# A change to a kernel

A Trainium2 kernel in raw Bass. Each change is traced through the code before it is run; then its result is given, and at the end why.

## The inputs

From the reference program:

~~~python
D_MODEL = 1024
BATCH = 1
SEQ = 512
DEPTH = 1
CHUNK = 64
Q_BLOCK = 128
GLA_HEADS = 4
GLA_DK = 128
GLA_DV = 256
GLA_RANK = 16
GLA_TAU = 16.0
GLA_QK = GLA_HEADS * GLA_DK
GLA_V = GLA_HEADS * GLA_DV
FOX_HEADS = 8
FOX_HD = 128
FOX_W = FOX_HEADS * FOX_HD
N_EXPERTS = 32
TOP_K = 4
D_FF = 1024
SWIGLU_LIMIT = 7.0
SWIGLU_ALPHA = 1.702
MOE_BLOCK = 128
LN_EPS = 1e-5
DEEPNORM_ALPHA = (2 * DEPTH) ** 0.25
DEEPNORM_BETA = (8 * DEPTH) ** -0.25
IN_SPLITS = (GLA_QK, GLA_QK, GLA_V, GLA_RANK, GLA_V, FOX_W, FOX_W, FOX_W, FOX_HEADS, D_MODEL, D_MODEL)
IN_COLS = sum(IN_SPLITS)
kernel_name = "gla_fox_gated_hybrid_moe_deepnorm"
_drawn_inputs = setup_inputs
def setup_inputs(seed: int = 0) -> dict:
    key = jax.random.key(seed)
    ks = jax.random.split(key, 24)
    L, D, E = DEPTH, D_MODEL, N_EXPERTS
    nrm = lambda k, shape: jax.random.normal(k, shape, jnp.float32)
    col_scale = np.ones((IN_COLS,), np.float32)
    off = 2 * GLA_QK
    col_scale[off:off + GLA_V] = DEEPNORM_BETA
    off = 2 * GLA_QK + GLA_V + GLA_RANK + GLA_V + 2 * FOX_W
    col_scale[off:off + FOX_W] = DEEPNORM_BETA
    w_in = nrm(ks[1], (L, D, IN_COLS)) * (D ** -0.5) * jnp.asarray(col_scale)
    return {
        "x": nrm(ks[0], (BATCH, SEQ, D)),
        "ln_in_g": 1.0 + 0.02 * nrm(ks[2], (D,)),
        "ln_in_b": 0.02 * nrm(ks[3], (D,)),
        "w_in": w_in,
        "w_gla_gate_up": nrm(ks[4], (L, GLA_RANK, GLA_QK)) * (GLA_RANK ** -0.5),
        "b_gla_gate": 1.0 + 0.5 * nrm(ks[5], (L, GLA_QK)),
        "g_gla_norm": 1.0 + 0.02 * nrm(ks[6], (L, GLA_DV)),
        "b_forget": 4.0 + 0.5 * nrm(ks[7], (L, FOX_HEADS)),
        "w_gla_proj": nrm(ks[8], (L, GLA_V, D)) * (GLA_V ** -0.5) * DEEPNORM_BETA,
        "w_fox_proj": nrm(ks[9], (L, FOX_W, D)) * (FOX_W ** -0.5) * DEEPNORM_BETA,
        "w_out": nrm(ks[10], (L, D, D)) * (D ** -0.5) * DEEPNORM_BETA,
        "ln_mix_g": 1.0 + 0.02 * nrm(ks[11], (L, D)),
        "ln_mix_b": 0.02 * nrm(ks[12], (L, D)),
        "w_router": nrm(ks[13], (L, D, E)) * (D ** -0.5),
        "b_router": 0.01 * nrm(ks[14], (L, E)),
        "w_gate_up": nrm(ks[15], (L, E, D, 2 * D_FF)) * (D ** -0.5) * DEEPNORM_BETA,
        "b_gate_up": 0.02 * nrm(ks[16], (L, E, 2 * D_FF)),
        "w_down": nrm(ks[17], (L, E, D_FF, D)) * (D_FF ** -0.5) * DEEPNORM_BETA,
        "b_down": 0.02 * nrm(ks[18], (L, E, D)),
        "ln_ffn_g": 1.0 + 0.02 * nrm(ks[19], (L, D)),
        "ln_ffn_b": 0.02 * nrm(ks[20], (L, D)),
    }
def setup_inputs(seed=0):
    import zlib
    import numpy as np
    out = dict(_drawn_inputs(seed))
    spreads = {}
    factors = {'w_gla_gate_up': 4.491,
     'g_gla_norm': 29.232,
     'b_forget': 57.112,
     'b_router': 6.92,
     'b_gate_up': 8.0,
     'b_down': 6.319,
     'ln_ffn_g': 8.042,
     'ln_ffn_b': 8.362,
     'w_fox_proj': 3.687}
    for name, (base, spread) in spreads.items():
        noise = np.random.default_rng([zlib.crc32(name.encode()), seed]).standard_normal(out[name].shape)
        drawn = base * np.exp(spread * noise) if base else spread * noise
        out[name] = __import__('jax').numpy.asarray(drawn.astype(out[name].dtype))
    for name, factor in factors.items():
        out[name] = (out[name] * factor).astype(out[name].dtype)
    return out
~~~

## The kernel

This version passes the check below. Parts that the changes do not touch are left out, as marked.

~~~python
import numpy as np
import concourse.bass as bass
from concourse import mybir
ALU = mybir.AluOpType
ACT = mybir.ActivationFunctionType
F32 = mybir.dt.float32
F32R = mybir.dt.float32r
BF16 = mybir.dt.bfloat16
I32 = mybir.dt.int32
U32 = mybir.dt.uint32
AX_X = mybir.AxisListType.X
P = 128
D = 1024
T = 512
TT = T // P
KT = D // P
# ... lines 17 to 22 left out
E = 32
# ... lines 24 to 29 left out
OVMAX = 16
# ... lines 31 to 42 left out
RAW, SPL = 4, 3
XRAW, XSPL = 6, 4
HK = KT // 2
# ... lines 46 to 57 left out
NCD = len(DENSE)
# ... lines 59 to 67 left out
GUC, DNC = KT, 4
STEPC = GUC + DNC
# ... lines 70 to 78 left out
        self.engine, self.sem, self.start, self.used = engine, sem, start, 0
# ... lines 80 to 88 left out
def build(nc, a, out):
    base = -(-nc.sbuf_base // 128) * 128
    def at(name, kb, shape, dtype=F32):
        return nc.alloc_sbuf_tensor_at(name, shape, dtype, offset=base + int(kb * 1024))
# ... lines 93 to 134 left out
    h2 = at("h2", 80, [P, TT, D])
    lnmix_g = at("lnmix_g", 160, [P, D])
    lnmix_b = at("lnmix_b", 164, [P, D])
    h2T = at("h2T", 128, [P, KT, T])
# ... lines 139 to 144 left out
    ovflag = at("ovflag", 106, [3 * E, 1])
# ... lines 146 to 164 left out
    bd = at("bd", 108, [P, D])
    row_t = at("row_t", 108, [P, D])
# ... lines 167 to 173 stand in the diff
    wlo2 = at("wlo2", 112, [P, CE], F32R)
    slots = at("slots", 124, [P, TT, P], F32R)
    slots1 = at("slots1", 126, [P, TT, P], F32R)
    xT1_hi = at("xT1_hi", 176, [P, KT, P], F32R)
    xT1_lo = at("xT1_lo", 120, [P, KT, P], F32R)
    pre = at("pre", 144, [P, 2, CE])
    xg = at("xg", 144, [P, D])
    xT_hi = at("xT_hi", 148, [P, KT, P], F32R)
    xT_lo = at("xT_lo", 152, [P, KT, P], F32R)
    gate_t = at("gate_t", 156, [P, FF])
    up_t = at("up_t", 160, [P, FF])
    act_t = at("act_t", 164, [P, FF])
    aT_hi = at("aT_hi", 168, [P, KT, P], F32R)
# ... lines 187 to 192 stand in the diff
    incl = at("incl", 193, [P, P])
    strict = at("strict", 193.5, [P, P])
# ... lines 195 to 198 left out
    w_rt = at("w_rt", 197.5, [P, KT, E])
    sm_raw = at("sm_raw", 198.5, [P, KT, RANK + FH])
    sm_hi = at("sm_hi", 199.25, [P, KT, RANK + FH], F32R)
    sm_lo = at("sm_lo", 200, [P, KT, RANK + FH], F32R)
# ... lines 203 to 233 left out
    queue = vec(4, 2)
# ... lines 235 to 241 left out
    psA = nc.alloc_psum_tensor("psA", [P, 4, 512], F32)
    psX = nc.alloc_psum_tensor("psX", [P, 4, 512], F32)
    psD, psT = psX[:, 0:2, :], psX[:, 2:4, :]
    h_dram = nc.dram_tensor("h_dram", [T, D], F32, kind="Internal").ap()
    h2_dram = nc.dram_tensor("h2_dram", [T, D], F32, kind="Internal").ap()
    list_dram = nc.dram_tensor("list_dram", [P * LE, 2], F32, kind="Internal").ap()
    acc_dram = nc.dram_tensor("acc_dram", [T, D], F32, kind="Internal").ap()
    bgu_dram = nc.dram_tensor("bgu_dram", [2, E * 2 * FF], F32R, kind="Internal").ap()
    bgu_rows = bgu_dram.rearrange("s (e c) -> s e c", e=E)
    S = nc.alloc_semaphore
# ... lines 252 to 259 left out
    bias_out = S("bias_out")
    h_norm, h_turned, hT_hi_s, hT_lo_s, h_out, h_back = (
# ... lines 262 to 270 stand in the diff
    ds_done, st_ready, go_done, otok_ready, go_turned, gla_out = (
        S("ds_done"), S("st_ready"), S("go_done"), S("otok_ready"), S("go_turned"), S("gla_out"))
# ... lines 273 to 281 left out
    pre_in = [S(f"pre_in{n}") for n in range(2)]
# ... lines 283 to 292 stand in the diff
    bd_in, gt_done, gT_ready = S("bd_in"), S("gt_done"), S("gT_ready")
# ... lines 294 to 299 left out
    gu_done, up_ev = S("gu_done"), S("up_ev")
    gate_min, silu_done, act_ready = S("gate_min"), S("silu_done"), S("act_ready")
    aturn_done, aT_hi_s, aT_lo_s = S("aturn_done"), S("aT_hi_s"), S("aT_lo_s")
# ... lines 303 to 308 stand in the diff
    none_left, match_seq = S("none_left"), S("match_seq")
# ... lines 310 to 318 left out
    def bcast(vector, n=D):
# ... lines 320 to 338 left out
    def tile_no(i, c):
        return STEPC * (i - 1) + GUC + c
    def down_used(i):
# ... lines 342 to 347 stand in the diff
        ss = c % XSPL
        return (whi[:, ss, :], wlo[:, ss, :]) if ss < SPL else (whi2[:], wlo2[:])
# ... lines 350 to 357 left out
    def logits_at(t):
        return psA[:, 2, 0:E] if t == TT - 1 else psX[:, 1, t * E:(t + 1) * E]
# ... lines 360 to 362 left out
    def _(sp):
        def load_x(t):
            sp.dma_start(xt[:, t, :], x_tiles[t]).then_inc(x_in[t], 16)
        def load_params():
# ... lines 367 to 378 left out
            sp.dma_start(bias_raw[:], a["b_gate_up"][0].rearrange("e (q c) -> (e q) c", c=512)).then_inc(bias_in, 16)
# ... lines 380 to 439 left out
        sp.wait_ge(y_out, 16 * (E - 2))
        finish(0)
        sp.wait_ge(routed, 1)
# ... lines 443 to 456 left out
    def _(pool):
# ... lines 458 to 541 left out
        def gather(tables, turned):
# ... lines 543 to 548 left out
            pool.sem_inc(gathers, 1)
            g.indirect_dma_start(xg[:], None, h2_dram, bass.IndirectOffsetOnAxis(ap=gidx[:, 0:1], axis=0),
                                 bounds_check=token_bound, oob_is_err=False).then_inc(xg_in, 16)
        def scatter(i):
            pool.wait_ge(y_ready, i + 1)
            if isinstance(i, int) and i == 0:
                pool.wait_ge(acc_out, 16 * TT)
            else:
                pool.wait_ge(y_out, 16 * i)
            pool.sem_inc(scatters, 1)
            g.indirect_dma_start(acc_dram, bass.IndirectOffsetOnAxis(ap=didx[:, 0:1], axis=0), y_t[:], None,
                                 bounds_check=token_bound, oob_is_err=False, compute_op=ALU.add).then_inc(y_out, 16)
# ... lines 561 to 566 stand in the diff
            g.dma_start(bd[32 * r:32 * (r + 1), :], a["b_down"][0]).then_inc(bd_in, 16)
        for t in range(TT):
# ... lines 569 to 572 left out
        pool.wait_ge(gu_done, 1)
        load_bgu(1)
        gather(3, 2)
        list_tile(2)
        list_tile(3)
# ... lines 578 to 584 stand in the diff
            pool.wait_ge(ridx_ready, 1)
            pool.wait_ge(stage_ready, TT + t + 1)
            pool.wait_ge(y_out, 16 * (i - 1))
            g.indirect_dma_start(acc_dram, bass.IndirectOffsetOnAxis(ap=ridx[:, t:t + 1], axis=0), h2[:, t, :], None,
                                 bounds_check=token_bound, oob_is_err=False, compute_op=ALU.add).then_inc(bias_added, 16)
# ... lines 590 to 602 stand in the diff
            body(i, False)
        body(E - 2, False)
        pool.wait_ge(y_out, 16 * (E - 2))
# ... lines 606 to 620 left out
        with pool.If(count > 0):
# ... lines 622 to 624 left out
            pool.wait_ge(y_out, 16 * (E - 1))
            pool.sem_inc(scatters, 1)
            g.indirect_dma_start(acc_dram, bass.IndirectOffsetOnAxis(ap=ridx[:, 1:2], axis=0), y_t[:], None,
                                 bounds_check=token_bound, oob_is_err=False).then_inc(y_out, 16)
            with pool.Fori(0, count) as j:
                e = pool.value_load(ovtab[0:1, bass.ds(j, 1)], min_val=0, max_val=E - 1)
                gather(E + 4 + j, E + j)
                load_bgu(e)
# ... lines 633 to 637 left out
        pool.sem_inc(scatters, 1)
# ... lines 639 to 641 left out
    def _(act):
        s_ = nc.scalar
# ... lines 644 to 646 left out
        def dense_hi(c):
# ... lines 648 to 650 left out
            s_.copy(whi[:, c % SPL, :], raw[:, c % RAW, :]).then_inc(hi_ready, 1)
# ... lines 652 to 660 left out
        def x_root(t):
# ... lines 662 to 664 left out
            s_.activation(rstd[:, t:t + 1], asq[:, t:t + 1], ACT.Sqrt, bias=eps_c, scale=1.0 / D).then_inc(std_ready, 1)
        def h_hi(t):
            act.wait_ge(h_turned, t + 2)
            ps = psX[:, 2 * (t % 2):2 * (t % 2) + 2, :].rearrange("p b (k c) -> p (b k) c", k=4)
            s_.copy(hT_hi[:, :, t * P:(t + 1) * P], ps).then_inc(hT_hi_s, 1)
# ... lines 670 to 673 left out
        def row_stats(n, row, chain):
# ... lines 675 to 678 left out
            s_.activation(lstd[:, n:n + 1], lsum[:, 2 * n + 1:2 * n + 2], ACT.Sqrt, bias=eps_f,
                          scale=1.0 / D).then_inc(std_ready, 1)
        def final_stats(t, loaded, chain):
# ... lines 682 to 686 left out
            s_.activation(rstd[:, t:t + 1], asq[:, t:t + 1], ACT.Sqrt, bias=eps_f, scale=1.0 / D).then_inc(std_ready, 1)
# ... lines 688 to 694 left out
        s_.copy(lnin_g[:], psA[:, 0:2, :].rearrange("p b c -> p (b c)")).then_inc(lnin_ready, 1)
        h_hi_half(1)
        dense_hi(1)
        s_.copy(lnin_b[:], psA[:, 2:4, :].rearrange("p b c -> p (b c)")).then_inc(lnin_ready, 1)
# ... lines 699 to 707 left out
        s_.copy(sm_hi[:], sm_raw[:]).then_inc(small_hi, 1)
        act.wait_ge(bias_in, 16)
        s_.copy(bias_hi[:], bias_raw[:]).then_inc(small_hi, 1)
        def evacuate(c, half):
# ... lines 712 to 716 left out
            if kind in BY_TOKEN:
                if kind == "gv" and half == 0:
                    act.wait_ge(h_out, 16 * TT)
                for t in (2 * half, 2 * half + 1):
                    src = psA[:, t, :]
                    pair = j // 2
                    if kind == "fv":
                        ins = s_.copy(fv[:, 4 * pair:4 * pair + 4, t, :], src.rearrange("p (h c) -> p h c", h=4))
                    else:
                        ins = s_.copy({"gk": gk, "gv": gv}[kind][:, t, 512 * pair:512 * (pair + 1)], src)
                    if t % 2 == 0:
                        ins.then_inc(act_half, 1)
            else:
                i = 2 * j + half
                src = psA[:, bank, :]
# ... lines 732 to 737 left out
                elif kind == "fk":
                    ins = s_.copy(fqk[j % 2][:, 1, half, :], src)
# ... lines 740 to 744 left out
        def log_sigmoid_tail(dst, src):
            seq.link(s_.activation(dst, src, ACT.Abs))
            seq.link(s_.activation(dst, dst, ACT.Exp, scale=-1.0))
# ... lines 748 to 763 stand in the diff
                s_.copy(la_hi[:], la[:]).then_inc(la_ready, 1)
            if s in (8, 9):
# ... lines 766 to 774 left out
            if s == 11:
                act.wait_ge(tot_done, 2)
                s_.copy(decay.rearrange("p h (t j) -> p (h t) j", j=2),
# ... lines 778 to 792 left out
            if s == FSLOT:
                act.wait_ge(f_done, 1)
                s_.copy(fcum, psX[:, 0, 0:TT * FH].rearrange("p (t h) -> p t h", t=TT)).then_inc(f_evac, 1)
# ... lines 796 to 799 left out
            if 2 <= q < ATT_SLOTS + 2:
                for b, (h, t) in enumerate(attention_tiles(q - 2)):
                    act.wait_ge(at_out, 2 * (q - 2) + b + 1)
                    s_.copy(foxT[:, h, t * P:(t + 1) * P], psX[:, 2 + b, 0:P]).then_inc(at_evac, 1)
# ... lines 804 to 809 left out
            if 1 <= q < ATT_SLOTS + 1:
                for b, (h, t) in enumerate(attention_tiles(q - 1)):
                    act.wait_ge(at_turn, 2 * (q - 1) + b + 1)
                    n = P * (t + 1)
                    s_.copy(probsT[:, b, 0:n], psX[:, 2 + b, 0:n]).then_inc(at_probT, 1)
            if GRS0 <= s < GRS0 + 4:
# ... lines 816 to 819 left out
                s_.copy(gr_hi[:, pair, :], gr[:, pair, :]).then_inc(gr_hi_s, 1)
# ... lines 821 to 828 left out
        for u in range(4):
            pair = slice(2 * u, 2 * u + 2)
            s_.copy(hT_hi[:, pair, :], foxT[:, pair, :]).then_inc(fox_hi, 1)
        for c in range(NPROJ + 2, NCD):
            dense_hi(c)
        def mix_high(i):
            act.wait_ge(dve_half, 2 * (NCD - NPROJ) - KT + i + 1)
            s_.copy(mix_hi[:, i, :], mix[:, i, :]).then_inc(mix_hi_s, 1)
        for i in range(4):
            mix_high(i)
        for j in range(4):
            raw_wait(act, NCD + j)
            act.wait_ge(half_done, 2 * (NCD - SPL + j // 2 + 1))
            s_.copy(wo_high(j), raw[:, (NCD + j) % RAW, :]).then_inc(wo_hi_s, 1)
# ... lines 843 to 847 left out
        def tile_hi(slot, uses, n, c):
# ... lines 849 to 851 left out
            else:
                act.wait_ge(tile_used, n - XSPL + 1)
            s_.copy(xsplit(c)[0], xraw(slot)).then_inc(hi_ready, 1)
        def pre_hi(n):
# ... lines 856 to 860 left out
            s_.copy(xsplit(n)[0], pre[:, n, :]).then_inc(hi_ready, 1)
        def step_hi(i, c):
            tile_hi(tile_slot(c), tile_uses(i, c), tile_no(i, c), c)
        def h2_turned_out(t):
            for half in range(2):
                act.wait_ge(h2_turned, 2 * t + half + 1)
                ps = psX[:, 2 + half, :].rearrange("p (k c) -> p k c", k=4)
                s_.copy(h2T[:, 4 * half:4 * half + 4, t * P:(t + 1) * P], ps).then_inc(h2T_evac, 1)
        def logits_out(t):
# ... lines 870 to 872 left out
            s_.copy(logitsT[:], psX[:, 0, 0:P]).then_inc(lg_out, 1)
# ... lines 874 to 895 left out
        def turned_hi(done, count, dst, sem):
            act.wait_ge(done, count)
            ps = psT.rearrange("p b (k c) -> p (b k) c", k=4)
            s_.copy(dst[:], ps).then_inc(sem, 1)
# ... lines 900 to 905 stand in the diff
            s_.activation(y_t[:], psD.rearrange("p b c -> p (b c)"), ACT.Copy,
                          scale=queue[:, 0, 1:2]).then_inc(y_ready, 1)
        def y_evac(i, free, src=psD):
            act.wait_ge(tile_used, down_used(i))
# ... lines 910 to 914 left out
        s_.copy(xT_hi[:], psA[:, 0:2, :].rearrange("p b (k c) -> p (b k) c", k=4)).then_inc(xT_hi_s, 1)
# ... lines 916 to 918 left out
        s_.copy(gT[:], psX[:, 2, 0:P]).then_inc(gT_ready, 1)
        step_hi(1, 0)
        turned_hi(xt_done, 2, xT1_hi, xT_hi_s)
# ... lines 922 to 927 left out
        for c in range(XSPL + 3, STEPC):
# ... lines 929 to 934 stand in the diff
        turned_hi(aturn_done, 2, aT_hi, aT_hi_s)
# ... lines 936 to 940 left out
        def body(i):
            second = isinstance(i, int) and i == 2
            for c in range(XSPL, STEPC):
# ... lines 944 to 947 left out
                if second and c == 9:
# ... lines 949 to 954 stand in the diff
            turned_hi(aturn_done, i + 1, aT_hi, aT_hi_s)
# ... lines 956 to 958 left out
        for c in range(XSPL, STEPC):
# ... lines 960 to 966 left out
        turned_hi(aturn_done, E, xT_hi, aT_hi_s)
# ... lines 968 to 975 left out
        act.wait_ge(tile_used, down_used(E - 1))
        row_stats(1, psA[:, 0:2, :].rearrange("p b c -> p (b c)"), fin)
        act.wait_ge(last_ready, 2)
        act.wait_ge(y_out, 16 * (E - 1))
        s_.copy(y_t[:], psA[:, 0:2, :].rearrange("p b c -> p (b c)")).then_inc(y_ready, 1)
        act.wait_ge(routed, 1)
        count = act.value_load(ovtab[0:1, 2 * OVMAX:2 * OVMAX + 1], min_val=0, max_val=OVMAX)
        with act.If(count > 0):
            with act.Fori(0, count) as j:
                turned_hi(xt_done, E + 1 + j, xT_hi, xT_hi_s)
                for c in range(GUC):
                    tile_hi(c % XRAW, NMAIN // XRAW + BODY_USES * j + c // XRAW + 1, NMAIN + STEPC * j + c, c)
                silu(E + j)
                for c in range(GUC, STEPC):
                    tile_hi(c % XRAW, NMAIN // XRAW + BODY_USES * j + c // XRAW + 1, NMAIN + STEPC * j + c, c)
# ... lines 991 to 995 left out
    def _(dve):
# ... lines 997 to 1011 left out
        def h_lo(t):
            dve.wait_ge(hT_hi_s, t + 2)
            ps = psX[:, 2 * (t % 2):2 * (t % 2) + 2, :].rearrange("p b (k c) -> p (b k) c", k=4)
            cols = slice(t * P, (t + 1) * P)
            v.tensor_tensor(hT_lo[:, :, cols], ps, hT_hi[:, :, cols].bitcast(F32), ALU.subtract).then_inc(hT_lo_s, 1)
# ... lines 1017 to 1019 left out
        def first_apply():
# ... lines 1021 to 1023 left out
            for half in range(2):
                row = xt[:, 0, 512 * half:512 * (half + 1)]
                seq.link(v.scalar_tensor_tensor(row, row, mv[:, 0, 0:1], psA[:, half, :], ALU.subtract, ALU.mult))
                v.scalar_tensor_tensor(row, row, rstd[:, 0:1], psA[:, 2 + half, :], ALU.mult, ALU.add).then_inc(h_norm, 1)
# ... lines 1028 to 1066 left out
        def hook(s):
            if s == 5:
                dve.wait_ge(la_ln, 1)
                v.scalar_tensor_tensor(la[:], psX[:], 0.0, la[:], ALU.min, ALU.subtract).then_inc(la_ready, 1)
            if s == 6:
                dve.wait_ge(la_ready, 2)
                v.tensor_tensor(la_lo[:], la[:], la_hi[:].bitcast(F32), ALU.subtract).then_inc(la_ready, 1)
# ... lines 1074 to 1079 left out
            if s == 10:
                dve.wait_ge(fl_evac, 1)
# ... lines 1082 to 1184 left out
        def pre_lo(n):
            dve.wait_ge(hi_ready, NCD + n + 1)
            hi, lo = xsplit(n)
            v.tensor_tensor(lo, pre[:, n, :], hi.bitcast(F32), ALU.subtract).then_inc(lo_ready, 1)
# ... lines 1189 to 1194 left out
        def mix_half(t, half):
            cols = slice(512 * half, 512 * (half + 1))
# ... lines 1197 to 1201 left out
        def mix_norm(t):
# ... lines 1203 to 1208 left out
            for half in range(2):
                cols = slice(512 * half, 512 * (half + 1))
# ... lines 1211 to 1219 left out
        def choose(t):
# ... lines 1221 to 1230 left out
            v.tensor_reduce(member[:, t, :], hot[:, t].rearrange("p k e -> p e k"), AX_X, ALU.add).then_inc(mem_ready, 1)
            dve.wait_ge(mem_ready, t + 1)
# ... lines 1233 to 1244 left out
        def place(t):
            seq.join()
            dve.wait_ge(pos_done, t + 1)
            seq.link(v.tensor_tensor(posm[:, t, 0:E], posb[:, t, :], psX[:, 1, P + t * E:P + (t + 1) * E], ALU.add))
            v.tensor_scalar(slots[:, t, :], iota[:, 0:P], posm[:, t, 0:1], None, ALU.is_equal).then_inc(placed, 1)
# ... lines 1250 to 1258 left out
        def tile_lo(slot, n, c):
            dve.wait_ge(hi_ready, NCD + n + 1)
            hi, lo = xsplit(c)
            v.tensor_tensor(lo, xraw(slot), hi.bitcast(F32), ALU.subtract).then_inc(lo_ready, 1)
# ... lines 1263 to 1287 left out
        slot_rows(slice(1, 2), iota[:, 0:P], slots1)
# ... lines 1289 to 1292 left out
        v.tensor_tensor(xT_lo[:], psA[:, 0:2, :].rearrange("p b (k c) -> p (b k) c", k=4), xT_hi[:].bitcast(F32),
# ... lines 1294 to 1299 left out
        v.tensor_copy(gate_s[:], gate_s[:]).then_inc(vals_ready, 1)
# ... lines 1301 to 1305 left out
        def take_table(x, chain):
            dve.wait_ge(tab_done, x + 1)
            chain.mark(v.tensor_reduce(queue[:, 3, 1:2], psD[:, 0, 2:4], AX_X, ALU.add))
            if isinstance(x, int) and x <= 1:
# ... lines 1310 to 1313 left out
            dve.wait_ge(xg_in, 16 * (x - 1))
# ... lines 1315 to 1317 left out
        def turned_lo(hi_sem, count, hi, lo, sem):
            dve.wait_ge(hi_sem, count)
            ps = psT.rearrange("p b (k c) -> p (b k) c", k=4)
            v.tensor_tensor(lo[:], ps, hi[:].bitcast(F32), ALU.subtract).then_inc(sem, 1)
# ... lines 1322 to 1328 stand in the diff
                            -LIMIT, ALU.min, ALU.max).then_inc(up_ev, 1)
        def swiglu_out(i):
            dve.wait_ge(silu_done, i + 1)
            dve.wait_ge(up_ev, i + 1)
# ... lines 1333 to 1336 left out
        slot_rows(slice(2, 3), iota[:, 0:P], slots)
# ... lines 1338 to 1343 left out
        ins.then_inc(counts_in, 1)
        step_lo(1, 0)
        turned_lo(xT_hi_s, 2, xT1_hi, xT1_lo, xT_lo_s)
        shift_queue(seq)
        step_lo(1, 1)
        swiglu_in(0)
# ... lines 1350 to 1357 left out
        def body(i, chain):
            first = isinstance(i, int) and i == 1
            if first:
                slot_rows(bass.ds(i + 2, 1), iota[:, 0:P], slots)
            step_lo(i, XSPL)
            if first:
                turned_lo(aT_hi_s, 1, aT_hi, aT_lo, aT_lo_s)
# ... lines 1365 to 1377 stand in the diff
                                    ALU.mult).then_inc(ovhot_ready, 1)
            if not first:
                dve.wait_ge(y_out, 16 * (i - 1))
                chain.mark(v.tensor_copy(didx[:], lrows[:, bass.ds(i - 1, 1)]))
                chain.mark(v.tensor_copy(queue[:, 0, 1:2], ltab[:, bass.ds(i - 1, 1), 1]))
                dve.wait_ge(xg_in, 16 * (i + 1))
                chain.join()
                v.tensor_copy(gidx[:], lrows[:, bass.ds(i + 2, 1)]).then_inc(tab_ready, 1)
# ... lines 1386 to 1392 stand in the diff
            swiglu_in(i)
            turned_lo(xT_hi_s, i + 2, xT_hi, xT_lo, xT_lo_s)
# ... lines 1395 to 1415 left out
        dve.wait_ge(y_out, 16 * (E - 2))
# ... lines 1417 to 1420 left out
        step_lo(E - 1, STEPC - 3)
# ... lines 1422 to 1436 left out
        def final_norm(base, fin):
            for t in range(TT):
# ... lines 1439 to 1441 left out
                fin.link(v.scalar_tensor_tensor(row, row, anmean[:, t:t + 1], lnffn_g[:], ALU.add, ALU.mult))
                v.scalar_tensor_tensor(row, row, rstd[:, t:t + 1], lnffn_b[:], ALU.mult, ALU.add).then_inc(fin_ready, 1)
        def row_norm(n, src, row, fin):
            dve.wait_ge(std_ready, 3 * TT + n + 1)
            fin.link(v.reciprocal(lstd[:, n:n + 1], lstd[:, n:n + 1]))
            fin.link(v.scalar_tensor_tensor(row, src, lmean[:, n:n + 1], lnffn_g[:], ALU.add, ALU.mult))
# ... lines 1448 to 1455 left out
        row_norm(1, psA[:, 0:2, :].rearrange("p b c -> p (b c)"), up_t[:], fin)
        start = seq.used
        count = dve.value_load(ovtab[0:1, 2 * OVMAX:2 * OVMAX + 1], min_val=0, max_val=OVMAX)
        with dve.If(count > 0):
            with dve.Fori(0, count) as j:
                chain = Steps(dve, dve_seq, start + (DVE_OV_LINKS + 1) * j)
                e = dve.value_load(ovtab[0:1, bass.ds(j, 1)], min_val=0, max_val=E - 1)
                first = dve.value_load(ovtab[0:1, bass.ds(j + OVMAX, 1)], min_val=P, max_val=3 * P)
                dve.wait_ge(y_out, 16 * (E + j))
                slot_rows(bass.ds(e, 1), iota[:, bass.ds(first, P)], slots)
# ... lines 1466 to 1469 left out
                v.tensor_scalar(gidx[:], psD[:, 0, 0:1], BIG, None, ALU.add).then_inc(tab_ready, 1)
# ... lines 1471 to 1477 stand in the diff
                turned_lo(aT_hi_s, E + 1 + j, aT_hi, aT_lo, aT_lo_s)
                dve.wait_ge(y_out, 16 * (E + j + 1))
                ov_used = chain.used
            dve.sem_inc(over_done, 1)
# ... lines 1482 to 1484 left out
    def _(pe):
        mm = nc.tensor.matmul
        def passes(dst, stat, mov, first, last):
            (sh, sl), (mh, ml) = stat, mov
            mm(dst, sh, mh, start=first, stop=False)
            mm(dst, sh, ml, start=False, stop=False)
            return mm(dst, sl, mh, start=False, stop=last)
        def turn(dst, src, done):
            for k in range(KT):
# ... lines 1494 to 1502 left out
        for b in range(4):
            row = slice(32 * b, 32 * b + 1)
            ins = mm(psA[:, b, :], ones[row, :], ln_rows[row, :], start=True, stop=True)
# ... lines 1506 to 1537 left out
        def chunk_half(c, half):
# ... lines 1539 to 1553 left out
            hiv = whi[:, ss, :].rearrange("p (k c) -> p k c", k=KT)
            lov = wlo[:, ss, :].rearrange("p (k c) -> p k c", k=KT)
# ... lines 1556 to 1560 left out
            else:
                dst = psA[:, bank, :]
                col = slice(half * P, (half + 1) * P)
                for k in range(KT):
                    ins = passes(dst, (hiv[:, k, col], lov[:, k, col]), (moving[0][:, k, :], moving[1][:, k, :]),
                                 k == 0, k == KT - 1)
            ins.then_inc(half_done, 1)
        def hook(s):
            if s == 3:
                pe.wait_ge(small_hi, 1)
                pe.wait_ge(small_lo, 1)
# ... lines 1572 to 1592 stand in the diff
                    mm(psX[:, t, :], suffix[:], la_hi[:, t, :], start=True, stop=False)
                    mm(psX[:, t, :], suffix[:], la_lo[:, t, :], start=False, stop=True).then_inc(suf_done, 1)
# ... lines 1595 to 1604 left out
            if GLA0 <= s < GLA0 + 3 * GH:
                h, part = divmod(s - GLA0, 3)
                if part == 0:
# ... lines 1608 to 1613 left out
                    for n in range(NCH):
                        rows = slice(CHUNK * (n % 2), CHUNK * (n % 2 + 1))
# ... lines 1616 to 1619 left out
                if part == 1:
                    pe.wait_ge(st_ready, h + 1)
                    for n in range(NCH):
                        rows = slice(CHUNK * (n % 2), CHUNK * (n % 2 + 1))
# ... lines 1624 to 1719 left out
        def turn_h2(t, half):
# ... lines 1721 to 1723 left out
            for k in range(4):
                cols = slice((4 * half + k) * P, (4 * half + k + 1) * P)
# ... lines 1726 to 1737 left out
        def turn_logits(t):
# ... lines 1739 to 1741 left out
            elif t >= 1:
                pe.wait_ge(mem_ready, t)
            if 1 <= t < TT - 1:
                pe.wait_ge(placed, t)
# ... lines 1746 to 1748 left out
        def positions(t):
            pe.wait_ge(mem_ready, t + 1)
# ... lines 1751 to 1753 left out
            mm(dst, strict[:], member[:, t, :], start=t == 0, stop=True).then_inc(pos_done, 1)
        def pick(t):
            pe.wait_ge(placed, t + 1)
            if t == 0:
                pe.wait_ge(wo_evac, 2 * (TT - 1))
            for k in range(KT):
                ins = mm(psA[:, k // 4, (k % 4) * P:(k % 4 + 1) * P], h2[:, t, k * P:(k + 1) * P],
                         slots[:, t, :].bitcast(F32), start=t == 0 and k % 4 == 0, stop=t == TT - 1 and k % 4 == 3,
                         skip_group_check=True)
# ... lines 1763 to 1766 left out
        for t in range(TT):
            if t >= 2:
                pe.wait_ge(wo_evac, 2 * (t - 1))
            for j in range(4):
                hi = wo_high(j).rearrange("p (k c) -> p k c", k=HK)
                lo = raw_lo[:, (NCD + j) % RAW, :].rearrange("p (k c) -> p k c", k=HK)
# ... lines 1773 to 1810 left out
        def table(x, e):
            if isinstance(x, int) and x == 0:
                pe.wait_ge(vals_ready, 1)
# ... lines 1814 to 1816 left out
            src = slots1 if isinstance(x, int) and x == 1 else slots
# ... lines 1818 to 1820 left out
        def overflow_counts():
# ... lines 1822 to 1840 stand in the diff
            for b in range(4):
                if after_first and b == 2:
                    pe.wait_ge(up_ev, 1)
                cols = slice(b * 512, (b + 1) * 512)
                ins = passes(psA[:, b, :], (parts[0][:, c, :], parts[1][:, c, :]), (hi[:, cols], lo[:, cols]), c == 0,
                             False)
            ins.then_inc(tile_used, 1)
        def first_tile():
            tile_ready(0)
            hi, lo = xsplit(0)
            pe.wait_ge(xT_hi_s, 1)
            for b in (2, 3, 0, 1):
                if b == 0:
                    pe.wait_ge(xT_lo_s, 1)
                cols = slice(b * 512, (b + 1) * 512)
                mm(psA[:, b, :], xT_hi[:, 0, :], hi[:, cols], start=True, stop=False)
                mm(psA[:, b, :], xT_hi[:, 0, :], lo[:, cols], start=False, stop=False)
            for b in range(4):
                ins = mm(psA[:, b, :], xT_lo[:, 0, :], hi[:, b * 512:(b + 1) * 512], start=False, stop=False)
            ins.then_inc(tile_used, 1)
        def gate_up_bias(i):
            pe.wait_ge(bgu_in, 32 * (i + 1))
            for b in range(4):
                rows = slice(32 * b, 32 * b + 2)
                ins = mm(psA[:, b, :], ones_r[rows, :], bgu[rows, :], start=False, stop=True)
            ins.then_inc(gu_done, 1)
        def down(n, c, q, dst=psD, parts=(aT_hi, aT_lo), opened=False):
            tile_ready(n)
            hi, lo = xsplit(c)
            for kk in range(2):
                k = 2 * q + kk
                for b in range(2):
                    cols = slice(kk * D + b * 512, kk * D + (b + 1) * 512)
                    ins = passes(dst[:, b, :], (parts[0][:, k, :], parts[1][:, k, :]), (hi[:, cols], lo[:, cols]),
                                 k == 0 and not opened, k == KT - 1)
            ins.then_inc(tile_used, 1)
        def gate_bias(half):
            for t in range(TT):
                rows = slice(E * t, E * (t + 1))
                mm(psX[:, t, :], gT[rows, :], bd[rows, 512 * half:512 * (half + 1)], start=True,
                   stop=True).then_inc(stage_done, 1)
        def turn_x(x):
            pe.wait_ge(xg_in, 16 * x)
# ... lines 1884 to 1892 left out
        for c in range(1, GUC):
            gate_up(c, c, (xT_hi, xT_lo))
# ... lines 1895 to 1904 left out
        gate_up_bias(0)
        pe.wait_ge(tab_ready, 2)
        table(2, 2)
        def body(i):
            first = isinstance(i, int) and i == 1
            second = isinstance(i, int) and i == 2
            split_ready(xT_hi_s, xT_lo_s, i + 1)
# ... lines 1912 to 1920 stand in the diff
                    if c == 4:
# ... lines 1922 to 1924 left out
                if c == GUC - 2:
                    if first:
# ... lines 1927 to 1934 left out
                    gate_bias(0)
# ... lines 1936 to 1942 stand in the diff
            turn_x(i + 1)
            if first:
                pe.wait_ge(tab_ready, i + 3)
                pe.wait_ge(routed, 1)
            else:
                pe.wait_ge(y_ready, i - 1)
            for q in range(DNC):
                down(tile_no(i, GUC + q), GUC + q, q)
            turn_a(i, i + 1)
        body(1)
        body(2)
# ... lines 1954 to 1967 stand in the diff
                pe.wait_ge(match_seq, 3)
                turn_a(E - 1, E - 1)
            down(tile_no(E - 1, GUC + q), GUC + q, q)
        def add_rows(stat, rows, first):
            for b in range(2):
                mm(psA[:, b, :], stat[:], rows[:, b * 512:(b + 1) * 512], start=first, stop=False)
        pe.wait_ge(up_ev, E)
# ... lines 1975 to 1977 left out
        for q in range(DNC):
            down(tile_no(E, q), q, q, psA[:, 0:2, :], (xT_hi, xT_lo), True)
# ... lines 1980 to 1983 left out
        with pe.If(count > 0):
            with pe.Fori(0, count) as j:
# ... lines 1986 to 1988 left out
                turn_x(E + j)
# ... lines 1990 to 1996 stand in the diff
                    down(NMAIN + STEPC * j + GUC + q, GUC + q, q)
    block.__exit__(None, None, None)
_INS = ['x', 'ln_in_g', 'ln_in_b', 'w_in', 'w_gla_gate_up', 'b_gla_gate', 'g_gla_norm', 'b_forget', 'w_gla_proj',
        'w_fox_proj', 'w_out', 'ln_mix_g', 'ln_mix_b', 'w_router', 'b_router', 'w_gate_up', 'b_gate_up', 'w_down',
        'b_down', 'ln_ffn_g', 'ln_ffn_b']
def kernel(**inputs):
# ... lines 2003 to 2011 left out
    out = nc.dram_tensor("out_h", (1, T, D), F32, kind="ExternalOutput").ap()
# ... lines 2013 to 2015 left out
~~~

## The check

Each version is built for the chip and then run in the instruction-level simulator with its race detector on. The run must end, and the outputs must be finite and agree with the reference within bounds. A version can fail by a data race, a semaphore race, a deadlock, NaN or inf, wrong values, a read of memory that it has not written, or a refusal by the build. The simulator fills memory that was never written with NaN and refuses most reads of bytes that still belong to an earlier tile.

## Change 1, to the kernel above

~~~diff
--- before.py
+++ after.py
@@ -167,7 +167,7 @@
     ridx = at("ridx", 191.78125, [P, TT], U32)
     match = at("match", 104, [P, P])
     tokens = at("tokens", 104.5, [P, P])
-    lnffn_g = at("lnffn_g", 120, [P, D])
+    lnffn_g = at("lnffn_g", 203, [P, D])
     lnffn_b = at("lnffn_b", 172, [P, D])
     raw2 = at("raw2", 128, [P, XRAW - RAW, CE])
     whi2 = at("whi2", 96, [P, CE], F32R)
@@ -187,6 +187,8 @@
     y_t = at("y_t", 176, [P, D])
     bgu = at("bgu", 180, [P, 512], F32R)
     aT_lo = at("aT_lo", 184, [P, KT, P], F32R)
+    bias_row = at("bias_row", 182, [P, 512])
+    bias_all = at("bias_all", 120, [P, 4, 512])
     acc = at("acc", 80, [P, TT, D])
     ident = at("ident", 192, [P, P])
     suffix = at("suffix", 192.5, [P, P], F32R)
@@ -262,9 +264,9 @@
         S("h_norm"), S("h_turned"), S("hT_hi_s"), S("hT_lo_s"), S("h_out"), S("h_back"))
     half_done = S("half_done")
     act_half, dve_half = S("act_half"), S("dve_half")
-    small_done, smT_evac = S("small_done"), S("smT_evac")
-    fl_done, fl_evac = S("fl_done"), S("fl_evac")
-    gate_pre, la_ln, la_ready = S("gate_pre"), S("la_ln"), S("la_ready")
+    smT_evac = S("smT_evac")
+    fl_evac = S("fl_evac")
+    low_product, la_ln, la_ready = S("low_product"), S("la_ln"), S("la_ready")
     suf_done, kd_exp, kd_mul = S("suf_done"), S("kd_exp"), S("kd_mul")
     tot_done, dec_ready, lsf_ln, lsf_ready = S("tot_done"), S("dec_ready"), S("lsf_ln"), S("lsf_ready")
     lsf_in = S("lsf_in")
@@ -283,10 +285,9 @@
     early_done, early_ready = S("early_done"), S("early_ready")
     blank_ready, list_blank, list_rows, list_out, ltab_in = (
         S("blank_ready"), S("list_blank"), S("list_rows"), S("list_out"), S("ltab_in"))
-    counts_in, placed, vals_ready, counts_done = S("counts_in"), S("placed"), S("vals_ready"), S("counts_done")
-    mem_ready, pos_done, flag_ready, pre_done, ovhot_ready, ovlist_done, routed = (
-        S("mem_ready"), S("pos_done"), S("flag_ready"), S("pre_done"), S("ovhot_ready"),
-        S("ovlist_done"), S("routed"))
+    counts_in, placed, vals_ready, ov_product = S("counts_in"), S("placed"), S("vals_ready"), S("ov_product")
+    mem_ready, pos_done, flag_ready, ovhot_ready, routed = (
+        S("mem_ready"), S("pos_done"), S("flag_ready"), S("ovhot_ready"), S("routed"))
     slot_ready, tab_done, tab_ready = S("slot_ready"), S("tab_done"), S("tab_ready")
     xg_in, xt_done, xT_hi_s, xT_lo_s = S("xg_in"), S("xt_done"), S("xT_hi_s"), S("xT_lo_s")
     tile_used = S("tile_used")
@@ -303,6 +304,8 @@
     y_ready, y_out = S("y_ready"), S("y_out")
     gathers, scatters = S("gathers"), S("scatters")
     bgu_in = S("bgu_in")
+    brow_in, bias_spread, seeded = S("brow_in"), S("bias_spread"), S("seeded")
+    spreads = S("spreads")
     acc_in = [S(f"acc_in{t}") for t in range(TT)]
     acc_out, last_in, last_ready, last_out = S("acc_out"), S("last_in"), S("last_ready"), S("last_out")
     fin_ready, fin_out, over_done = S("fin_ready"), S("fin_out"), S("over_done")
@@ -342,6 +345,8 @@
         if not isinstance(i, int):
             return STEPC * i + 2 * GUC + DNC
         return STEPC * i + 2 * GUC + DNC if i < E - 1 else NMAIN
+    def gu_used(i):
+        return STEPC * i + DNC
     def xraw(slot):
         return raw[:, slot, :] if slot < RAW else raw2[:, slot - RAW, :]
     def xsplit(c):
@@ -561,6 +566,18 @@
         def load_bgu(e):
             for part in range(2):
                 g.dma_start(bgu[part:P:32, :], bgu_rows[part, e, :].rearrange("(n c) -> n c", c=512)).then_inc(bgu_in, 16)
+        def load_row(e):
+            pool.wait_ge(bias_spread, 4 * (e - 2))
+            g.dma_start(bias_row[0:P:32, :], a["b_gate_up"][0][e].rearrange("(n c) -> n c", c=512)).then_inc(brow_in, 16)
+        def spread_row(e):
+            pool.wait_ge(brow_in, 16 * (e - 1))
+            if isinstance(e, int) and e == 2:
+                pool.wait_ge(gu_done, 2)
+            else:
+                pool.wait_ge(seeded, e - 2)
+            pool.sem_inc(spreads, 1)
+            for n in range(4):
+                g.partition_broadcast(bias_all[:, n, :], bias_row[32 * n:32 * n + 1, :]).then_inc(bias_spread, 1)
         load_bgu(0)
         gather(None, None)
         for r in range(TT):
@@ -578,7 +595,8 @@
         pool.wait_ge(list_out, 16 * TT * TOPK)
         g.dma_start(ltab[:], list_dram.rearrange("(p e) c -> p e c", p=P)).then_inc(ltab_in, 16)
         pool.wait_ge(routed, 1)
-        pool.wait_ge(gu_done, 2)
+        g.dma_start(bias_row[0:P:32, :], a["b_gate_up"][0][2].rearrange("(n c) -> n c", c=512)).then_inc(brow_in, 16)
+        spread_row(2)
         g.dma_start(lnffn_g[:], bcast(a["ln_ffn_g"][0])).then_inc(lnffn_in, 16)
         g.dma_start(lnffn_b[:], bcast(a["ln_ffn_b"][0])).then_inc(lnffn_in, 16)
         def add_bias(t, i):
@@ -590,13 +608,14 @@
             pool.wait_ge(bias_added, 16 * (t + 1))
         def body(i, last):
             if not last:
-                pool.wait_ge(gu_done, i + 1)
-                load_bgu(i + 1)
                 if not isinstance(i, int) or i < E - 2:
+                    load_row(i + 2)
                     gather(i + 3, i + 2)
             if isinstance(i, int) and 3 <= i < 3 + TT:
                 add_bias(i - 3, i)
             scatter(i - 1)
+            if not last and (not isinstance(i, int) or i < E - 2):
+                spread_row(i + 2)
         for i in range(1, 3 + TT):
             body(i, False)
         with pool.Fori(3 + TT, E - 2) as i:
@@ -748,16 +767,16 @@
             return s_.activation(dst, dst, ACT.Ln, bias=1.0)
         def hook(s):
             if s == 3:
-                act.wait_ge(small_done, 1)
+                act.wait_ge(low_product, 1)
                 for r in range(TT):
                     rows = slice(32 * r, 32 * r + RANK + FH)
                     ins = s_.copy(smT[rows, :], psX[0:RANK + FH, 2, r * P:(r + 1) * P])
                 ins.then_inc(smT_evac, 1)
             if s == 4:
-                act.wait_ge(fl_done, 1)
+                act.wait_ge(low_product, 2)
                 s_.copy(fl[:], psX[:, :, 0:FH]).then_inc(fl_evac, 1)
             if s == 5:
-                act.wait_ge(gate_pre, 1)
+                act.wait_ge(low_product, 3)
                 log_sigmoid_tail(la[:], psX[:]).then_inc(la_ln, 1)
             if s == 6:
                 act.wait_ge(la_ready, 1)
@@ -900,6 +919,10 @@
         def silu(i):
             act.wait_ge(gate_min, i + 1)
             s_.activation(act_t[:], gate_t[:], ACT.Silu, scale=SLOPE).then_inc(silu_done, 1)
+        def seed(e):
+            act.wait_ge(up_ev, e)
+            act.wait_ge(bias_spread, 4 * (e - 1))
+            s_.copy(psA[:], bias_all[:]).then_inc(seeded, 1)
         def y_evac_over(j, free):
             act.wait_ge(tile_used, NMAIN + STEPC * j + STEPC)
             act.wait_ge(tab_ready, free)
@@ -929,6 +952,7 @@
             step_hi(1, c)
         turned_hi(xt_done, 3, xT_hi, xT_hi_s)
         silu(1)
+        seed(2)
         for c in range(XSPL):
             step_hi(2, c)
         y_evac(0, 4)
@@ -949,6 +973,7 @@
                     stage(1)
             turned_hi(xt_done, i + 2, xT_hi, xT_hi_s)
             silu(i)
+            seed(i + 1)
             for c in range(XSPL):
                 step_hi(i + 1, c)
             y_evac(i - 1, i + 3)
@@ -1322,7 +1347,15 @@
         def by_pair(tile):
             return tile.rearrange("t (q k p) -> t q k p", p=P, k=2)
         def swiglu_in(i):
-            dve.wait_ge(gu_done, i + 1)
+            if isinstance(i, int) and i < 2:
+                dve.wait_ge(gu_done, i + 1)
+            else:
+                dve.wait_ge(tile_used, gu_used(i))
+            clip(i)
+        def swiglu_in_over(j):
+            dve.wait_ge(gu_done, 3 + j)
+            clip(E + j)
+        def clip(i):
             v.tensor_scalar(by_pair(gate_t), psA[:, 0:2, :].rearrange("t b (q p k) -> t (b q) k p", p=P, k=2), LIMIT,
                             None, ALU.min).then_inc(gate_min, 1)
             v.tensor_scalar(by_pair(up_t), psA[:, 2:4, :].rearrange("t b (q p k) -> t (b q) k p", p=P, k=2), LIMIT,
@@ -1365,13 +1398,13 @@
             for c in range(XSPL + 1, XSPL + 5):
                 step_lo(i, c)
                 if first and c == XSPL + 2:
-                    dve.wait_ge(counts_done, 1)
+                    dve.wait_ge(ov_product, 1)
                     v.tensor_scalar(ovflag[:], psX[0:3 * E, 1, 0:1], ovbase[0:3 * E], None,
                                     ALU.is_gt).then_inc(flag_ready, 1)
                     dve.wait_ge(flag_ready, 1)
                     v.tensor_copy(ovpre[:], ovflag[:]).then_inc(flag_ready, 1)
                 if first and c == XSPL + 3:
-                    dve.wait_ge(pre_done, 1)
+                    dve.wait_ge(ov_product, 2)
                     v.tensor_copy(ovpre[:], psX[0:3 * E, 1, 1:2]).then_inc(ovhot_ready, 1)
                     dve.wait_ge(ovhot_ready, 1)
                     v.tensor_scalar(ovhot[:], iota[0:3 * E, 0:OVMAX], ovpre[:], ovflag[:], ALU.is_equal,
@@ -1386,7 +1419,7 @@
             else:
                 shift_queue(chain)
                 take_table(i + 2, chain)
-                dve.wait_ge(ovlist_done, 1)
+                dve.wait_ge(ov_product, 3)
                 v.tensor_copy(ovtab[:], psX[0:1, 1, 4:4 + 2 * OVMAX + 1]).then_inc(routed, 1)
             for c in range(XSPL + 5, STEPC):
                 step_lo(i, c)
@@ -1471,7 +1504,7 @@
                 turned_lo(xT_hi_s, E + 1 + j, xT_hi, xT_lo, xT_lo_s)
                 for c in range(GUC):
                     tile_lo(c % XRAW, NMAIN + STEPC * j + c, c)
-                swiglu_in(E + j)
+                swiglu_in_over(j)
                 swiglu_out(E + j)
                 for c in range(GUC, STEPC):
                     tile_lo(c % XRAW, NMAIN + STEPC * j + c, c)
@@ -1572,21 +1605,21 @@
                 for k in range(KT):
                     ins = passes(psX[0:RANK + FH, 2, :], (sm_hi[:, k, :], sm_lo[:, k, :]),
                                  (hT_hi[:, k, :], hT_lo[:, k, :]), k == 0, k == KT - 1)
-                ins.then_inc(small_done, 1)
+                ins.then_inc(low_product, 1)
             if s == 4:
                 pe.wait_ge(smT_evac, 1)
                 for t in range(TT):
                     rows = slice(32 * t, 32 * t + RANK + FH)
                     ins = mm(psX[:, t, 0:FH], smT[rows, :], ident[rows, 32 * t + RANK:32 * t + RANK + FH],
                              start=True, stop=True)
-                ins.then_inc(fl_done, 1)
+                ins.then_inc(low_product, 1)
             if s == 5:
                 pe.wait_ge(fl_evac, 1)
                 pe.wait_ge(params_in, 192)
                 for t in range(TT):
                     rows = slice(32 * t, 32 * (t + 1))
                     ins = mm(psX[:, t, :], smT[rows, :], w_up[rows, :], start=True, stop=True)
-                ins.then_inc(gate_pre, 1)
+                ins.then_inc(low_product, 1)
             if s in (8, 9):
                 pe.wait_ge(la_ready, 3)
                 for t in (2 * (s - 8), 2 * (s - 8) + 1):
@@ -1822,19 +1855,29 @@
             pe.wait_ge(counts_in, 1)
             for t in range(TT):
                 ins = mm(psX[0:3 * E, 1, 0:1], member3[:, t, :], ones[:, 0:1], start=t == 0, stop=t == TT - 1)
-            ins.then_inc(counts_done, 1)
+            ins.then_inc(ov_product, 1)
         def overflow_ranks():
             pe.wait_ge(flag_ready, 2)
-            mm(psX[0:3 * E, 1, 1:2], strict[0:3 * E, 0:3 * E], ovflag[:], start=True, stop=True).then_inc(pre_done, 1)
+            mm(psX[0:3 * E, 1, 1:2], strict[0:3 * E, 0:3 * E], ovflag[:], start=True, stop=True).then_inc(ov_product, 1)
         def overflow_list():
             pe.wait_ge(ovhot_ready, 2)
             mm(psX[0:1, 1, 4:4 + OVMAX], ovexp[0:3 * E], ovhot[:], start=True, stop=True)
             mm(psX[0:1, 1, 4 + OVMAX:4 + 2 * OVMAX], ovbase[0:3 * E], ovhot[:], start=True, stop=True)
             mm(psX[0:1, 1, 4 + 2 * OVMAX:5 + 2 * OVMAX], ovflag[:], ones[0:3 * E, 0:1], start=True,
-               stop=True).then_inc(ovlist_done, 1)
+               stop=True).then_inc(ov_product, 1)
         def tile_ready(n):
             pe.wait_ge(hi_ready, NCD + n + 1)
             pe.wait_ge(lo_ready, NCD + n + 1)
+        def gate_up_seeded(n, c):
+            tile_ready(n)
+            hi, lo = xsplit(c)
+            for b in range(4):
+                cols = slice(b * 512, (b + 1) * 512)
+                mm(psA[:, b, :], xT_hi[:, c, :], hi[:, cols], start=False, stop=False, skip_group_check=True)
+                mm(psA[:, b, :], xT_hi[:, c, :], lo[:, cols], start=False, stop=False, skip_group_check=True)
+                ins = mm(psA[:, b, :], xT_lo[:, c, :], hi[:, cols], start=False, stop=c == KT - 1,
+                         skip_group_check=True)
+            ins.then_inc(tile_used, 1)
         def gate_up(n, c, parts, after_first=False):
             tile_ready(n)
             hi, lo = xsplit(c)
@@ -1912,9 +1955,12 @@
             if first:
                 pe.wait_ge(gate_min, 1)
             else:
-                pe.wait_ge(up_ev, i)
+                pe.wait_ge(seeded, i - 1)
             for c in range(GUC):
-                gate_up(tile_no(i, c), c, (xT1_hi, xT1_lo) if first else (xT_hi, xT_lo), first and c == 0)
+                if first:
+                    gate_up(tile_no(i, c), c, (xT1_hi, xT1_lo), c == 0)
+                else:
+                    gate_up_seeded(tile_no(i, c), c)
                 if first:
                     if c == 2:
                         turn_a(0, 1)
@@ -1936,7 +1982,8 @@
                 if second and c == 5:
                     pe.wait_ge(stage_ready, TT)
                     gate_bias(1)
-            gate_up_bias(i)
+            if first:
+                gate_up_bias(i)
             if second:
                 pe.wait_ge(stage_ready, 2 * TT)
             split_ready(aT_hi_s, aT_lo_s, i)
@@ -1954,14 +2001,13 @@
         with pe.Fori(3, E - 1) as i:
             body(i)
         split_ready(xT_hi_s, xT_lo_s, E)
-        pe.wait_ge(up_ev, E - 1)
+        pe.wait_ge(seeded, E - 2)
         for c in range(GUC):
-            gate_up(tile_no(E - 1, c), c, (xT_hi, xT_lo))
+            gate_up_seeded(tile_no(E - 1, c), c)
             if c == 2:
                 split_ready(aT_hi_s, aT_lo_s, E - 1)
                 pe.wait_ge(match_seq, 1)
                 mm(psT[:, 0, 0:P], ones[:], tokens[:], start=True, stop=True).then_inc(match_seq, 1)
-        gate_up_bias(E - 1)
         pe.wait_ge(y_ready, E - 2)
         for q in range(DNC):
             if q == DNC - 1:
@@ -1990,7 +2036,7 @@
                 split_ready(xT_hi_s, xT_lo_s, E + 1 + j)
                 for c in range(GUC):
                     gate_up(NMAIN + STEPC * j + c, c, (xT_hi, xT_lo))
-                gate_up_bias(E + j)
+                gate_up_bias(2 + j)
                 turn_a(E + j, E + j)
                 split_ready(aT_hi_s, aT_lo_s, E + 1 + j)
                 for q in range(DNC):
~~~

### Trace

1. The diff, hunk by hunk.
 - lnffn_g moves from 120 to 203 (4 KiB).
 - New bias_row is 182..184 KiB; new bias_all is 120..128 KiB.
 - small_done, fl_done and gate_pre merge into low_product; counts_done, pre_done and ovlist_done merge into ov_product.
 - brow_in, bias_spread, seeded and spreads are new, as is gu_used.
 - Pool: load_row and spread_row are added, and the per-expert load_bgu is dropped from body.
 - ACT: seed(e) copies bias_all into psA.
 - DVE: swiglu_in waits on tile_used for i >= 2, and swiglu_in_over is new.
 - PE: gate_up_seeded starts no group; gate_up_bias stays for experts 0 and 1 and for the overflow loop.

2. Space and aliases. bias_row: bgu is 180 + 2 KiB = 182 and aT_lo starts at 184, so 182..184 lies between the printed neighbours. bias_all covers xT1_lo (120..124), slots (124..126) and slots1 (126..128). wlo2 ends at 120 if CE is 2048, and raw2 starts at 128. lnffn_g ends at base + 207 KiB. The last printed tile below it, sm_lo, ends at 200.75. Lines 203 to 233 and the value of base are not printed, so that total cannot be formed.

3. Does spread_row(2) overwrite live bytes at 120..128? It runs after `pool.wait_ge(routed, 1)` and `pool.wait_ge(gu_done, 2)`. The last reader of xT1_lo is gate_up of expert 1 at c = 7, which precedes gate_up_bias(1), whose end makes gu_done 2. The last main-loop reader of slots is table(3). DVE in body(1) calls `take_table(i + 2, chain)`, which waits for tab_done 4, and only then increments routed. slots1 serves table 1, earlier still. Later writes to slots are in the overflow loop, behind `dve.wait_ge(y_out, 16 * (E + j))`. That follows scatters that waited on y_ready, which ACT raised after the last seed. Closed in both directions.

4. bias_row. The first DMA brings brow_in to 16, and spread_row(2) waits for 16*(2-1) = 16. load_row(3) waits bias_spread 4 (the four broadcasts of expert 2) and takes brow_in to 32; spread_row(3) waits 32. Middle, e = 12: load waits 40, which is ten spreads (experts 2..11), and spread waits 176 = 11 DMAs. Last: Pool body(29) does load_row(31) and spread_row(31), bringing bias_spread to 120. body(30) fails `i < E - 2` and adds none. Only partitions 0, 32, 64 and 96 are read, and the DMA writes `bias_row[0:P:32, :]`, exactly those.

5. bias_all reuse. spread_row(e) waits seeded e-2. seed(2) is the first seed, so e = 3 waits 1, meaning seed(2) has read it; e = 31 waits 29, which is seed(30). seed(e) waits `4 * (e - 1)`: 4 for e = 2, 120 for e = 31. The four broadcasts in one row write disjoint n and read DMA-written data behind a wait, so the Q7-core warning about consecutive Pool instructions finds no Pool-to-Pool read. Operands are SBUF only, legal for an engine without PSUM access. The Trainium skill does not say whether partition_broadcast restricts the source's start partition (0, 32, 64, 96); that remains a risk.

6. psA hand-over. seed(e) waits up_ev e, that is both clips of expert e-1: up_ev rises on the second, and gate_min, on the first, was already awaited by `silu(e-1)` just before on ACT. The write starts after both DVE reads. PE body(i) waits seeded i-1: body(2) waits 1 (seed(2)), body(15) waits 14 (seed(15)), and the final expert 31 waits E-2 = 30 (seed(31)). No seed follows, and the tail waits `up_ev, E` before add_rows. Bank accesses by ACT, DVE and PE are therefore ordered.

7. Does a matmul with start=False add to an ACT-written seed? The Trainium skill's PSUM page warns that ScalarE writes do not alter the written bits, and that a seed is overwritten where a bit is clear. So the bits must be set. gate_up of expert 1 starts with c == 0 on each of four banks at 512 columns on all 128 partitions: the clear is followed by setting every bit. From then on the printed expert code puts nothing with start=True into psA: down goes to psD, gate_bias to psX, turn_x output is read from psT, until add_rows in the tail. All bits are set at body(2) and stay set, so bias + products accumulate. The overflow gate_up starts its own groups again.

8. Values. The seed is the fp32 row, split n by 512, the same order that `bias_raw` used with c=512. Each gate_up_seeded tile does hh, hl and lh for c = 0..7, as passes does. Nothing is added twice, since gate_up_bias is under `if first` in body and removed for E-1.

9. tile_used threshold. STEPC = 12, GUC = 8, DNC = 4. Expert 0's gate-up is 8 tiles; body(1) has 8 gate-up (total 16), 4 down (20). Body(2) gate-up ends at 28 = 12*2+4. Middle i = 15: 184. Expert 31: 376 = 12*31+4. gu_used(i) matches. PE matmuls complete in order, and the increment is on the last matmul of bank 3, so all four banks are done.

10. gu_done and bgu. Expert 0 gives 1, expert 1 gives 2, overflow j gives 3+j; swiglu_in_over waits 3+j. bgu_in: loads 0 and 1 give 64, overflow j makes 32*(3+j), and `gate_up_bias(2 + j)` waits exactly that. Is the load of bgu in the overflow ordered after expert 1's reads? Pool itself waited gu_done 2 in spread_row(2). Lines 633 to 637, which close an overflow trip, are left out; the load's position there is unchanged. Printed waits on gu_done elsewhere are 1 and 2 only.

11. Deadlock? Pool body(1): load_row(3), gather(4, 3), scatter(0) waits y_ready 1, then spread_row(3) waits seeded 1. ACT does seed(2) before y_evac(0), then body(2), where seed(3) needs bias_spread 8. Pool reaches that after y_evac(0), so ACT is not waiting on itself. Middle i: seed(i+1) on ACT needs Pool body(i-1) to pass scatter(i-2), which needs y_evac(i-2), issued in ACT body(i-1). Pool add_bias(0) in body(3) needs the stages of gate_bias(1), which PE issues in body(2) after seeded 1. No cycle. Body(30) Pool never waits for a missing seed.

12. Does dropping Pool's gu_done wait free the gather too early? Its arguments are (i+3, i+2): the table that DVE announces, and the turn of the previous xg. Those waits sit in left-out lines 543 to 548, but the count i+2 corresponds to turn_x(i+1). DVE also takes `xg_in, 16 * (i + 1)` before rewriting gidx.

13. Merged semaphores. low_product rises on PE at s = 3, 4, 5; each next product waits on smT_evac or fl_evac, raised after ACT saw the previous value. ov_product: ranks wait flag_ready 2, list waits ovhot_ready 2, both raised by DVE after earlier values. Each wait is met by one increment only.

14. Weighing. No printed line yields a fault. The riskiest access is the ACT seed under start=False matmuls; expert 1's full-width start closes the bits and `pe.wait_ge(seeded, i - 1)` closes the order. Remaining doubt lies in the room at 203..207 and the broadcast's source partitions. The forecast is a pass.

Verdict before the run: it passes the check (chance of passing: 77 in 100).

### Result

The version failed with a data race.

~~~text
RaceCondition: Serialization hazard (Pool instruction with Q7 core 2 reading SBUF partitions 32-47 then Pool instruction with Q7 core 0 reading SBUF partitions 32-47): the earlier instruction completes at semaphore $197 >= 48 and engine Pool has only waited for $197 >= 32 when the current instruction issues; two Q7 cores both reading, or both writing, the same 16 SBUF partitions at the same time can corrupt data and hang the Pool engine (seen on trn2 hardware). Make the Pool engine wait for the earlier instruction's completion before it issues the current one.
Earlier instruction:
I-786 :  PL DMACopy out=[dt.float32@xg_137_set:[[1024, 128], [1, 1024]]] in=[dt.float32@h2_dram_set:[[1024, 512], [1, 1024]], dt.uint32@gidx_169_set:[[1, 128], [1, 1]], R[Pool_val_511_722]] queue=qPoolDynamic mode=Copy oob_is_err=False cce_op=AluOpType.bypass single_packet=False ant_dge_precooked=False  update:S[xg_in]+=16
Current instruction:
I-795 :  PL PartitionBroadcast out=[dt.float32@bias_all_148_set+512:[[2048, 128], [1, 512]]] in=[dt.float32@bias_row_147_set+16384:[[512, 1], [1, 512]]] isa_opcode=240 verify=True op_name=PartitionBroadcast _channels=128  update:S[bias_spread]++1
~~~

## Trying a fix

The earlier instruction is the gather whose completion brings `xg_in` to 48: `gather(i + 3, i + 2)` in Pool `body(1)`. Its core 2 reads `gidx` on partitions 32-47. The current one is the n = 1 broadcast of `spread_row(3)`. Its source starts at partition 32, and cores count from there, so core 0 reads 32-47. Pool has waited only for 32. The added `spread_row(i + 2)` call sets this off. `scatter(i - 1)`, just before it, reads `didx` likewise and raises `y_out` to `16 * i`. A repair must await both: `16 * e` and `16 * (e - 2)`. In reverse, `scatter(29)` follows `spread_row(31)` with no `load_row` wait between, so `spread_row` should also await its own broadcasts. Inside `spread_row`, one place covers every expert.

~~~diff
--- before.py
+++ after.py
@@ -576,7 +576,10 @@
             else:
                 pool.wait_ge(seeded, e - 2)
+            pool.wait_ge(xg_in, 16 * e)
+            pool.wait_ge(y_out, 16 * (e - 2))
             pool.sem_inc(spreads, 1)
             for n in range(4):
                 g.partition_broadcast(bias_all[:, n, :], bias_row[32 * n:32 * n + 1, :]).then_inc(bias_spread, 1)
+            pool.wait_ge(bias_spread, 4 * (e - 1))
         load_bgu(0)
         gather(None, None)
~~~

For e = 3 the waits are 48 and 16, exactly the gather and scatter already issued; for e = 31 they are 496 and 464. For e = 2 they are 32 and 0. All awaited work is already issued by Pool, so no cycle arises. The closing wait, 120 at e = 31, separates the last broadcasts from `scatter(29)`. Remaining risk: the room at 203 for `lnffn_g`, another Pool reader on a left-out line, or a later fault hidden until now. A pass is more likely than not. Chance of passing: 74 in 100.

The patched version passed the check.

The pass confirms the three waits together; none was run alone, so the `didx` pair is unproven, and the patched version was not run on a chip. The wait for `xg_in` removes the reported pair, and the wait for `y_out` orders the like pair on `didx`. They could also stand before `spread_row(i + 2)`. The closing wait is more than needed: "`scatter(29)` follows `spread_row(31)` with no `load_row` wait between", yet `y_ready` 30 follows `seed(31)`, which waits for `bias_spread` 120.

## Why change 1 failed

The rule comes from the message: two Q7 cores must not both read, or both write, the same 16 SBUF partitions at once. The hazard is real on trn2, where it can corrupt data and hang the Pool engine. Before the change the printed Pool code had no broadcast, so an indirect DMA still in flight met no such reader. Pool's knowledge of the gathers came through `routed`, behind `take_table(3)`, and stops one gather short.

The trace in hindsight. Step 5 went wrong: "the Q7-core warning about consecutive Pool instructions finds no Pool-to-Pool read". It compared the broadcasts with one another and with the DMA that fills `bias_row`, and applied a warning that concerns data written by another core; the message reports two cores that both read. The other Pool instructions in flight were not tested.

Step 11 had the order on paper: `gather(4, 3)`, `scatter(0)`, then `spread_row(3)`. Both indirect DMAs read index tiles over 128 partitions. The waits of `spread_row` in the failing version name neither `xg_in` nor `y_out`.

Even `seeded` does not help in a middle trip: `seed(i + 1)` follows `turned_hi(xt_done, i + 2, ...)`, hence `turn_x(i + 1)` and `xg_in` at 16 × (i + 1), one gather short of 16 × (i + 2).

Step 5 did notice the starts 32, 64 and 96, but asked only whether they are legal; it did not ask which core reads them. Step 14 carried this into the pass.

To carry over. When a Pool instruction is added, map the cores of each Pool compute operand from its start partition and compare them with those of the other Pool instructions that may be in flight, before and after it, indirect DMAs with their index tiles included. Where two different cores both read, or both write, the same 16 partitions, the earlier instruction must be known to be complete before Pool issues the later one, by a wait or an explicit drain of Pool's own or through a chain of waits.
